# A change to a kernel

A Trainium2 kernel in Tile. Each change is traced through the code before it is run; then its result is given, and at the end why.

## The inputs

From the reference program:

~~~python
D_MODEL = 1024
BATCH = 1
SEQ = 1024
DEPTH = 1
DEC_BATCH = 8
DEC_SEQ = 4
PAST_LEN = 8192
PAGE_SIZE = 128
GDN_HEADS = 4
GDN_DK = 128
GDN_DV = 128
MLSTM_HEADS = 4
MLSTM_DQK = 64
MLSTM_DV = 64
SSD_HEADS = 4
SSD_HEAD_DIM = 64
SSD_GROUPS = 2
SSD_STATE = 128
CONV_WIDTH = 4
FFN_CONV_WIDTH = 3
D_FF = 2816
CHUNK = 64
EPS = 1e-6
GDN_QK = GDN_HEADS * GDN_DK
GDN_V = GDN_HEADS * GDN_DV
MLSTM_QK = MLSTM_HEADS * MLSTM_DQK
MLSTM_V = MLSTM_HEADS * MLSTM_DV
SSD_INNER = SSD_HEADS * SSD_HEAD_DIM
SSD_BC = SSD_GROUPS * SSD_STATE
D_MIX = GDN_V + MLSTM_V + SSD_INNER
CONV_DIM = 2 * GDN_QK + GDN_V + SSD_INNER + 2 * SSD_BC
IN_COLS = CONV_DIM + GDN_V + 2 * GDN_HEADS + 2 * MLSTM_QK + 2 * MLSTM_V + 2 * MLSTM_HEADS + SSD_INNER + SSD_HEADS
CONV_SIZES = (GDN_QK, GDN_QK, GDN_V, SSD_INNER, SSD_BC, SSD_BC)
REST_SIZES = (GDN_V, GDN_HEADS, GDN_HEADS, MLSTM_QK, MLSTM_QK, MLSTM_V, MLSTM_V,
              MLSTM_HEADS, MLSTM_HEADS, SSD_INNER, SSD_HEADS)
~~~

The reference program's inputs, by name, type and shape:

~~~text
x_prompt: float32 [1, 1024, 1024]
x_sample: float32 [8, 4, 1024]
state_conv: float32 [1, 8, 3, 2304]
state_gdn: float32 [1, 8, 4, 128, 128]
state_mlstm_c: float32 [1, 8, 4, 64, 64]
state_mlstm_n: float32 [1, 8, 4, 64]
state_mlstm_m: float32 [1, 8, 4]
state_ssd: float32 [1, 8, 4, 64, 128]
state_ffn_conv: float32 [1, 8, 2, 2816]
norm_mix_pre: float32 [1, 1024]
norm_mix_post: float32 [1, 1024]
norm_ffn_pre: float32 [1, 1024]
norm_ffn_post: float32 [1, 1024]
w_in: float32 [1, 1024, 4116]
conv_w: float32 [1, 4, 2304]
conv_b: float32 [1, 2304]
gdn_a_log: float32 [1, 4]
gdn_dt_bias: float32 [1, 4]
gdn_norm: float32 [1, 128]
mlstm_i_bias: float32 [1, 4]
mlstm_f_bias: float32 [1, 4]
mlstm_norm: float32 [1, 64]
ssd_a_log: float32 [1, 4]
ssd_dt_bias: float32 [1, 4]
ssd_d: float32 [1, 4]
ssd_norm: float32 [1, 256]
w_out: float32 [1, 1024, 1024]
ffn_w_up: float32 [1, 1024, 5632]
ffn_conv_w: float32 [1, 3, 2816]
ffn_conv_b: float32 [1, 2816]
ffn_w_down: float32 [1, 2816, 1024]
~~~

## The kernel

This version passes the check below. Parts that the changes do not touch are left out, as marked.

~~~python
from contextlib import ExitStack, nullcontext
from itertools import chain
import concourse.bass as bass
import concourse.tile as tile
from concourse import mybir
from concourse._compat import with_exitstack
F32 = mybir.dt.float32
F32R = mybir.dt.float32r
AF = mybir.ActivationFunctionType
ALU = mybir.AluOpType
AX = mybir.AxisListType
PSUM = bass.MemoryType.PSUM
DRAM = bass.MemoryType.DRAM
P = 128
D = 1024
SEQ = 1024
DB = 8
DS = 4
NS = DB * DS
T = SEQ + NS
KD = D // P
KH = KD // 2
G = 352
NG = 3
Q = 264
NQ = 4
LASTP = SEQ - (NQ - 1) * Q
PLAIN = 4
AHEAD = 400
NCH = SEQ // P
DFF = 2816
NF = DFF // P
EPS = 1e-6
NEG = -1e30
PARTS = ((0, 1), (1, 6), (6, 10), (10, 14), (14, 18), (18, 22))
SEC = dict(gq=0, gk=512, gv=1024, sx=1536, sb=1792, sc=2048, gg=2304, ga=2816, gb=2820,
           mq=2824, mk=3080, mv=3336, mo=3592, mi=3848, mf=3852, sz=3856, sdt=4112)
UNITS = [("gdn", h, (("gk", h, 4 + h), ("gq", h, h), ("gv", h, 8 + h))) for h in range(4)]
UNITS += [("ssd", g, (("sb", g, 14 + g), ("sc", g, 16 + g), ("sx", g, 12 + g))) for g in range(2)]
UNITS += [("ml", p, (("mk", p, None), ("mq", p, None), ("mv", p, None))) for p in range(2)]
U_GDN, U_SSD, U_ML = 0, 4, 6
U_MIX = 2
GATES = [("gg", h) for h in range(4)] + [("mo", 0), ("mo", 1), ("sz", 0), ("sz", 1)]
FILL = [0, 2, 1, ("mo", 0), 3, 4, ("sz", 0), ("mo", 1), 5, ("sz", 1), 6, 7, ("gg", 0), ("gg", 1), ("gg", 2), ("gg", 3)]
TILE_ORDER = [(s, i) for _, _, ts in UNITS for s, i, _ in ts] + GATES
V_NPRE, V_NPOST, V_FPRE, V_FPOST = 0, 8, 16, 24
V_CW, V_CB = 32, 32 + 72
V_FW, V_FB = 122, 122 + 66
V_GN, V_MN, V_SN = 210, 211, 212
V_BIAS, V_ALOG, V_SGN = 214, 215, 216
V_D = 217
V_DC = 217 + 4
NV = V_DC + 1
FIRST = 1500
WAIT = dict(
    inv4=3140, blocks_in=7470, blocks_out=12000, inv=1760, out=3400, rows=3000, exp=690, gdn_unit=3720,
    norms=2680, kk=3700, scan1=460, scan2=1130, scan3=480, norm=6000, ml_unit=1120, ml_decay=1780, ml_kq=1330,
    ml_kw=1020, ml_scan=1070, ml_post=3000, gate=5000, ssd_x=1540, ssd_b=1170, ssd_decay=4000, ssd_scan=1020,
    ssd_unit=6650, ssd_post=2800, s_decay=3970, state=430, s_hop=2530, outer=760, s_ml=3230, s_out=2100,
    s_norm=6310, rows1=9000, rows2=6960, rows3=8500, f_rows=(20000, 22000, 16000, 12500), f_wait=7000, f_piece=2600,
)
WARM = 8
XB = 4
FIN = 2
RSTD = [(1, 1), (1, 6), (2, 4)]
KS = (4, 5, 6, 7, 0, 1, 2, 3)
B16 = 16
LEVELS = (16, 32)
C_ID = 0
C_NEG = 128
C_LOW = 256
C_LV = C_LOW + 32
C_MH = C_LV + 128 * len(LEVELS)
C_MG = C_MH + 32
C_OB = C_MG + 16
NC_ = C_OB + P // B16
def constants():
    import numpy as np
    c = np.zeros((P, NC_ + 2 * P), np.float32)
    j, i = np.arange(P)[:, None], np.arange(P)[None, :]
    c[:, C_ID:C_ID + P] = np.eye(P)
    c[:, C_NEG:C_NEG + P] = np.where(j <= i, 0.0, NEG)
    c[:, NC_:NC_ + P] = np.where((j <= i) & (j // DS == i // DS), 0.0, NEG)
    c[:, NC_ + P:] = np.where(j < i, -1.0, 0.0)
    x = np.arange(2 * B16)[None, :]
    c[:, C_LOW:C_LOW + 2 * B16] = np.where((j % (2 * B16) // B16 == x // B16) & (j % B16 < x % B16), -1.0, 0.0)
    for n, s in enumerate(LEVELS):
        c[:, C_LV + P * n:C_LV + P * n + P] = ((j // s) % 2 == 1) & (j // (2 * s) == i // (2 * s)) & ((i // s) % 2 == 0)
    c[:, C_OB:C_OB + P // B16] = j // B16 == np.arange(P // B16)[None, :]
    b, h = (j % NS) // DS, j // NS
    x = np.arange(32)[None, :]
    c[:, C_MH:C_MH + 32] = (x // DB == h) & (x % DB == b)
    x = np.arange(16)[None, :]
    c[:, C_MG:C_MG + 16] = (x // DB == h // 2) & (x % DB == b)
    return c
class Weave:
    def __init__(self, before):
        self.before = before
        self.now = 0.0
        self.streams = []
    def add(self, gen, rank):
        self.streams.append([rank, gen, self.now, None])
        self.streams.sort(key=lambda s: s[0])
    def run(self, until):
        while not until():
            free = [s for s in self.streams if s[3] is None or s[3]()]
            s = next((s for s in free if s[2] <= self.now), None)
            if s is None:
                self.now = min(s[2] for s in free)
                continue
            s[3] = None
            try:
                with self.before() if s[0] < 8 else nullcontext():
                    v = next(s[1])
            except StopIteration:
                self.streams.remove(s)
                continue
            s[2] = self.now
            if callable(v):
                s[3] = v
            else:
                s[2] += v
def drain(gen):
    while True:
        try:
            next(gen)
        except StopIteration as e:
            return e.value
class Carve:
    def __init__(self, *parts):
        self.parts = [[p, 0] for p in parts]
    def tile(self, shape, dtype, name=None, bufs=None):
        n = 1
        for d in shape[1:]:
            n *= d
        for q in self.parts:
            p, at = q
            if at + n <= p.shape[1]:
                q[1] = at + n
                t = p[:, at:at + n]
                if len(shape) > 2:
                    names = " ".join("abcd"[:len(shape) - 1])
                    t = t.rearrange(f"p ({names}) -> p {names}",
                                    **{"abcd"[i]: shape[i + 1] for i in range(len(shape) - 1)})
                return t
        raise ValueError(name)
MIX = {("gg", h): h for h in range(4)} | {("mo", p): 4 + p for p in range(2)} | {("sz", g): 6 + g for g in range(2)}
def bc(ap, ax, n):
    a = ap.unsqueeze(ax)
    s = list(a.shape)
    s[ax] = n
    return a.to_broadcast(s)
@with_exitstack
def kernel_body(ctx: ExitStack, tc: tile.TileContext, I, O):
    nc = tc.nc
    weave = Weave(lambda: tc.high_priority(offset=FIRST))
    def mm(out, **kw):
        r = kw["rhs"]
        n = 1
        for d in r.shape[1:]:
            n *= d
        weave.now += max(n, 64) * (1 if r.dtype == F32R else 4) / 2.4
        return nc.tensor.matmul(out, **kw)
    def tr(out, in_, identity):
        weave.now += identity.shape[-1] * 2 / 2.4
        return nc.tensor.transpose(out, in_, identity)
    others = []
    def act(**kw):
        i = nc.scalar.activation(**kw)
        if kw["func"] in (AF.Exp, AF.Tanh, AF.Gelu_apprx_tanh):
            others.append(i)
        return i
    stt = nc.vector.scalar_tensor_tensor
    vtt = nc.vector.tensor_tensor
    vts = nc.vector.tensor_scalar
    gtt = nc.gpsimd.tensor_tensor
    gcopy = nc.gpsimd.tensor_copy
    dma = nc.sync.dma_start
    cst = ctx.enter_context(tc.tile_pool(name="cst", bufs=1))
    low, left, right = ExitStack(), ExitStack(), ExitStack()
    wp = ctx.enter_context(tc.tile_pool(name="wp", bufs=2))
    hnp = low.enter_context(tc.tile_pool(name="hnp", bufs=1))
    mxc = left.enter_context(tc.tile_pool(name="mxc", bufs=1))
    accp = ctx.enter_context(tc.tile_pool(name="accp", bufs=2, space=PSUM))
    sump = ctx.enter_context(tc.tile_pool(name="sump", bufs=1, space=PSUM))
    drp = ctx.enter_context(tc.tile_pool(name="drp", bufs=1, space=DRAM))
    vec = cst.tile([P, NV], F32, name="vec")
    con = mxc.tile([P, NC_], F32, name="con")
    cw2 = mxc.tile([P, 90], F32, name="cw2")
    conv_o = mxc.tile([P, 18, 27], F32, name="conv_o")
    st_conv = mxc.tile([P, 18, 24], F32, name="st_conv")
    ones = cst.tile([P, P], F32, name="ones")
    kons = cst.tile([P, 5], F32, name="kons")
    one1, half, mhalf, epsc = (kons[:, i:i + 1] for i in range(4))
    for ap, x in ((ones, 1.0), (one1, 1.0), (half, 0.5), (mhalf, -0.5), (epsc, EPS)):
        with tc.high_priority(offset=2 * FIRST):
            nc.gpsimd.memset(ap, x)
    ident = con[:, C_ID:C_ID + P]
    def col(v, p=P, p0=0):
        return vec[p0:p0 + p, v:v + 1]
    x1_dram = drp.tile([NQ, P, KD, Q], F32, name="x1_dram")
    hid_dram = drp.tile([NF, P, T], F32, name="hid_dram")
    rows_dram = drp.tile([16, SEQ], F32, name="rows_dram")
    samp_dram = drp.tile([9, 4, NS], F32, name="samp_dram")
    groups = [slice(g * G, (g + 1) * G) for g in range(NG)]
    quarters = [slice(q * Q, (q + 1) * Q) for q in range(NQ)]
    def load_w(src, kk, w=None, parts=None, cuts=1, tt=gtt):
        if w is None:
            w = wp.tile([P, kk, P], F32, name="w", bufs=3)
        wh, wl = parts or [wp.tile([P, kk, P], F32R, name=f"w{x}") for x in "hl"]
        for c in range(cuts):
            ks = slice(kk * c // cuts, kk * (c + 1) // cuts)
            dma(out=w[:, ks], in_=src[:, ks])
            nc.scalar.copy(out=wh[:, ks], in_=w[:, ks])
            tt(out=wl[:, ks], in0=w[:, ks], in1=wh[:, ks].bitcast(F32), op=ALU.subtract)
        return wh, wl
    def dense(pool, w, xs, kk, g, n=G):
        wh, wl = w
        ps = pool.tile([P, 512], F32, name="acc")
        ks = range(kk) if type(kk) is int else kk
        for k in ks:
            xh, xl = xs(k, g)
            mm(ps[:, :n], lhsT=wh[:, k, :], rhs=xh, start=(k == ks[0]), stop=False)
            mm(ps[:, :n], lhsT=wh[:, k, :], rhs=xl, start=False, stop=False)
            mm(ps[:, :n], lhsT=wl[:, k, :], rhs=xh, start=False, stop=(k == ks[-1]))
            yield 0
        return ps
    hw = []
    def hn_operand(k, g):
        return hw[k][:, groups[g]], hw[KD + k][:, groups[g]]
    def halves():
        hw.extend(hnp.tile([P, T], F32R, name=f"h{i}") for i in range(2 * KD))
    rs = [None] * NG
    def new_rs(g):
        rs[g] = mxc.tile([P, G], F32, name=f"rs{g}")
        return rs[g]
    def scaled(out, ps, g, a, b):
        r = rs[g][:, a:b]
        if len(out.shape) == 3:
            ps, r = (t.rearrange("p (b t) -> p b t", t=DS) for t in (ps[:, a:b], r))
        else:
            ps = ps[:, a:b]
        vtt(out=out, in0=ps, in1=r, op=ALU.mult)
    def rstd_of(r, ssum, pool=sump, name="po"):
        n = ssum[0].shape[-1]
        ps = pool.tile([P, 512], F32, name=name)[:, :n]
        for s in ssum:
            mm(ps, lhsT=ones, rhs=s, start=(s is ssum[0]), stop=(s is ssum[-1]))
        r = ps if r is None else r
        log = nc.scalar.activation(out=r, in_=ps, func=AF.Ln, scale=1.0 / D, bias=epsc)
        in_order(log, tables[-1])
        nc.scalar.activation(out=r, in_=r, func=AF.Exp, scale=-0.5)
        return r
    def in_order(later, earlier):
        tc.add_manual_dep(later.ins, earlier.ins.name,
                          mybir.DependencyInfo(mybir.DependencyClass.NoSync, mybir.DependencyReason.DATA),
                          reason="order of the activation tables")
    tables = []
    def log_tables():
        t = nc.scalar.preload_act_table_set("natural_log_exp_and_others")
        for i in others:
            in_order(t, i)
        others.clear()
        tables.append(t)
    def split_scaled(x, k, vcol, g):
        xh, xl = hn_operand(k, g)
        act(out=xh, in_=x, func=AF.Copy, scale=col(vcol + k))
        stt(out=xl, in0=x, scalar=col(vcol + k), in1=xh.bitcast(F32), op0=ALU.mult, op1=ALU.subtract)
    def square_sum(pool, x, ss, k):
        sq = ss[k] if k < len(ss) else pool.tile(list(x.shape), F32, name="sq1", bufs=2)
        act(out=sq, in_=x, func=AF.Square)
        if k == KD - 1 and len(ss) > 1:
            vtt(out=ss[0], in0=ss[0], in1=ss[1], op=ALU.add)
        if k == KD - 1 or k >= len(ss):
            i = k % 2 if k < KD - 1 else 0
            (gtt if len(ss) > 1 and k % 2 == 0 else vtt)(out=ss[i % len(ss)], in0=ss[i % len(ss)], in1=sq, op=ALU.add)
    def sums(pool, name, n=2, w=G):
        return [pool.tile([P, w], F32, name=f"{name}{i}") for i in range(n)]
    order = ExitStack()
    order.enter_context(tc.manual_schedule(engines={mybir.EngineType.PE}))
    with tc.high_priority(offset=2 * FIRST):
        warm = sump.tile([P, 512], F32, name="po")
        for _ in range(WARM):
            nc.tensor.matmul(warm[:, :P], lhsT=ones, rhs=ones, start=True, stop=True)
    log_tables()
    with tc.high_priority(offset=2 * FIRST):
        dma(out=vec, in_=I["vec"])
    n1 = right.enter_context(tc.tile_pool(name="n1", bufs=1, side="right"))
    vts(out=cw2, in0=vec[:, V_CW:V_CW + 90], scalar1=0.5, scalar2=None, op0=ALU.mult)
    with ExitStack() as ph:
        mbp = ph.enter_context(tc.tile_pool(name="mbp", bufs=3, space=PSUM))
        mcp = ph.enter_context(tc.tile_pool(name="mcp", bufs=2, space=PSUM))
        nat = ph.enter_context(tc.tile_pool(name="nat", bufs=1))
        cvp = ph.enter_context(tc.tile_pool(name="cvp", bufs=2))
        unp = ph.enter_context(tc.tile_pool(name="unp", bufs=2))
        ngam = nat.tile([P, NCH, 8], F32, name="ngam")
        neg = nat.tile([P, NCH, 4], F32, name="neg")
        beta = nat.tile([P, NCH, 4], F32, name="beta")
        dtc = nat.tile([P, NCH, 4], F32, name="dtc")
        scol = nat.tile([P, NCH, 4], F32, name="scol")
        em = nat.tile([P, NCH, 4], F32, name="em")
        scl = nat.tile([P, 9], F32, name="scl")
        sneg = nat.tile([P, 8], F32, name="sneg")
        kqG = nat.tile([P, 2, P], F32, name="kqG")
        vG = nat.tile([P, P], F32, name="vG")
        kqM = nat.tile([P, 3, P], F32, name="kqM")
        kqS = nat.tile([P, 3, P], F32, name="kqS")
        nc.gpsimd.memset(kqM, 0.0)
        nc.gpsimd.memset(kqS[:, 2, :], 0.0)
        hgn = kons[:, 4:5]
        def sample_view(ap):
            return ap.rearrange("p (b t) -> p b t", t=DS)
        def tile_w(s, i):
            if (s, i) in early:
                return early.pop((s, i))
            return load_w(I["w_in"][TILE_ORDER.index((s, i))], KD)
        gated = {}
        def gate(s, i, m):
            w = tile_w(s, i)
            room = cvp.tile([P, 1083], F32, name="pre") if s != "mo" else None
            x = room if s == "gg" else mix[m]
            for g in range(NG):
                a, b = g * G, (g + 1) * G
                ps = yield from dense(accp, w, hn_operand, KD, g)
                scaled(x[:, a:b], ps, g, 0, G)
                if s == "mo":
                    act(out=x[:, a:b], in_=x[:, a:b], func=AF.Tanh, scale=0.5)
                    continue
                th = room[:, groups[(g + 1) % NG]]
                act(out=th, in_=x[:, a:b], func=AF.Tanh, scale=0.5)
                n = b
                if s == "gg":
                    n = min(max(512 * min(max(done["outs"] - 2 * i, 0), 2), a), b)
                    gated[i] = b
                    if n < b:
                        stt(out=mix[m][:, n:b], in0=th[:, n - a:], scalar=1.0, in1=x[:, n:b], op0=ALU.add, op1=ALU.mult)
                if n > a:
                    stt(out=x[:, a:n], in0=th[:, :n - a], scalar=1.0, in1=x[:, a:n], op0=ALU.add, op1=ALU.mult)
                    if s == "gg":
                        vtt(out=mix[m][:, a:n], in0=mix[m][:, a:n], in1=x[:, a:n], op=ALU.mult)
        LK = 1084
        def samp(ap):
            return ap[:, 1027:1083].rearrange("p (b s) -> p b s", s=7)[:, :, 0:DS]
        def samples_of(pre):
            return pre[:, 1027:1083].rearrange("p (b s) -> p b s", s=7)
        def conv_in(t, pre=None):
            if pre is None:
                pre = cvp.tile([P, 1083], F32, name="pre")
            nc.gpsimd.memset(pre[:, 0:3], 0.0)
            gcopy(out=samples_of(pre)[:, :, 0:3], in_=st_conv[:, t, :].rearrange("p (b s) -> p b s", s=3))
            return pre
        def conv_scaled(pre, ps, g):
            if g < 2:
                scaled(pre[:, 3 + g * G:3 + (g + 1) * G], ps, g, 0, G)
            else:
                scaled(pre[:, 3 + 2 * G:1027], ps, g, 0, 320)
                scaled(samples_of(pre)[:, :, 3:7], ps, g, 320, 352)
        def conv_tile(s, i, t, y):
            begun = early_pre.pop((s, i), None)
            pre = conv_in(t) if begun is None else begun
            if begun is None:
                w = tile_w(s, i)
            blk = samples_of(pre)
            for g in range(NG):
                if begun is None:
                    ps = yield from dense(accp, w, hn_operand, KD, g)
                    conv_scaled(pre, ps, g)
                else:
                    yield lambda: rows_ln
                a, b = g * G, (g + 1) * G if g < 2 else 1080
                act(out=y[:, a:b], in_=pre[:, a + 3:b + 3], func=AF.Identity, bias=cw2[:, 72 + t:73 + t],
                    scale=cw2[:, 4 * t + 3:4 * t + 4])
                for j in (2, 1, 0):
                    stt(out=y[:, a:b], in0=pre[:, a + j:b + j], scalar=cw2[:, 4 * t + j:4 * t + j + 1], in1=y[:, a:b],
                        op0=ALU.mult, op1=ALU.add)
                if g == 2:
                    gcopy(out=conv_o[:, t, 0:3], in_=pre[:, 1024:1027])
                    gcopy(out=conv_o[:, t, 3:27].rearrange("p (b s) -> p b s", s=3), in_=blk[:, :, 4:7])
                th = act(out=pre[:, a:b], in_=y[:, a:b], func=AF.Tanh)
                if begun is not None:
                    in_order(th, rows_ln[0])
                stt(out=y[:, a:b], in0=pre[:, a:b], scalar=1.0, in1=y[:, a:b], op0=ALU.add, op1=ALU.mult)
        def plain_tile(s, i, y):
            w = tile_w(s, i)
            for g in range(NG):
                ps = yield from dense(accp, w, hn_operand, KD, g)
                if g < 2:
                    scaled(y[:, g * G:(g + 1) * G], ps, g, 0, G)
                else:
                    scaled(y[:, 2 * G:SEQ], ps, g, 0, 320)
                    scaled(samp(y), ps, g, 320, 352)
        unit = {}
        live, have, at = set(), set(), {}
        done = dict(begun=0, gdn=0, outs=0, half=0, sub=0, pres=0, ml=0, mlp=0, ssdp=0)
        def settled(n, t):
            yield lambda: n in have
            yield max(0.0, at[n] + t - weave.now)
        def unit_tiles(u):
            kind, i, ts = UNITS[u]
            if u == U_MIX:
                kq, v = mkq, mv
            else:
                live.add(u)
                kq = unp.tile([P, 2, LK], F32, name="kq")
                v = unp.tile([P, LK], F32, name="v")
            unit[u] = kq, v
            def tile(n, s, ti, t):
                y = v if n == 2 else kq[:, n, :]
                if t is None:
                    yield from plain_tile(s, ti, y)
                else:
                    yield from conv_tile(s, ti, t, y)
                if kind == "gdn":
                    dst = vG if n == 2 else kqG[:, n, :]
                    gcopy(out=sample_view(dst[:, NS * i:NS * i + NS]), in_=samp(y))
                elif kind == "ssd" and n < 2:
                    for q in range(2):
                        h = 2 * i + q
                        gcopy(out=sample_view(kqS[:, n, NS * h:NS * h + NS]), in_=samp(y))
                else:
                    dst = kqM if kind == "ml" else kqS
                    for q in range(2):
                        h = 2 * i + q
                        gcopy(out=sample_view(dst[64 * q:64 * q + 64, n, NS * h:NS * h + NS]),
                              in_=samp(y[64 * q:64 * q + 64]))
                left.remove(n)
            left = [0, 1, 2]
            for n, (s, ti, t) in enumerate(ts):
                if (s, ti) in early_pre:
                    weave.add(tile(n, s, ti, t), 8)
                else:
                    yield from tile(n, s, ti, t)
            yield lambda: not left
        def fill():
            todo = [n for n in FILL if n not in have]
            while todo:
                def can(n):
                    if type(n) is int:
                        return (n == U_MIX and "rows" in have) or (n != U_MIX and len(live) < 2)
                    return "rows" in have and MIX[n] < 5 or done["gdn"] >= 2 * (U_MIX - U_GDN + 1)
                n = next((n for n in todo if can(n)), None)
                if n is None:
                    yield lambda: any(can(n) for n in todo)
                    continue
                todo.remove(n)
                if type(n) is tuple:
                    yield from gate(*n, MIX[n])
                else:
                    yield from unit_tiles(n)
                have.add(n)
                at[n] = weave.now
            have.add("all")
        early, early_pre, rows_ln = {}, {}, []
        def begin(rw):
            pres = [rw.tile([P, 1083], F32, name=x) for x in ("lf", "li")]
            sp = rw.tile([36, T], F32, name="rsp")
            raw = rw.tile([P, T], F32, name="raw")
            def tile_of(t):
                return t[:, :D].rearrange("p (k c) -> p k c", c=P)
            room = unp.tile([P, 2, LK], F32, name="kq")
            whole = [wp.tile([P, KD, P], F32, name="w", bufs=3), tile_of(room[:, 0, :]), tile_of(room[:, 1, :])]
            high = [wp.tile([P, KD, P], F32R, name="wh"), n1.tile([P, KD, P], F32R, name="wh1"),
                    tile_of(unp.tile([P, LK], F32R, name="v"))]
            low = [wp.tile([P, KD, P], F32R, name="wl")] + [n1.tile([P, KD, P], F32R, name=f"wl{i}") for i in (1, 2)]
            ws = list(zip(whole, high, low))
            srcs = [I["w_sm"]] + [I["w_in"][j] for j in range(2)]
            sums_x = []
            banks = [(accp, "acc")] * 2 + [(mbp, "mb")] * 3 + [(mcp, "mc")] * 2 + [(mbp, "mb"), (accp, "acc")]
            def finish(g, ps):
                with tc.high_priority(offset=FIRST):
                    scaled(raw[:, groups[g]], ps[0], g, 0, G)
# ... lines 472 to 478 left out
            for g in range(NG):
# ... lines 480 to 484 left out
                with tc.high_priority(offset=2 * FIRST) if g < 1 else nullcontext():
                    for k0, k1 in ([(0, 1), (1, 2)] if g < 1 else [(0, 2)]) + [(k, k + 2) for k in range(2, KD, 2)]:
                        x = n1.tile([P, 2, G], F32, name="xg", bufs=XB)
# ... lines 488 to 507 left out
                for k in range(KD):
                    xh, xl = hn_operand(k, g)
                    for (w, wh, wl), p in zip(ws, ps):
                        mm(p[:, :G], lhsT=wh[:, k, :], rhs=xh, start=(k == 0), stop=False)
                        mm(p[:, :G], lhsT=wh[:, k, :], rhs=xl, start=False, stop=False)
                        mm(p[:, :G], lhsT=wl[:, k, :], rhs=xh, start=False, stop=(k == KD - 1))
# ... lines 514 to 530 left out
        def small_rows(rw, raw, sp):
# ... lines 532 to 553 left out
            yield WAIT["rows1"]
# ... lines 555 to 606 left out
            yield WAIT["rows2"]
# ... lines 608 to 612 left out
            have.add("rows")
        def sample_rows():
            yield WAIT["rows3"]
# ... lines 616 to 780 left out
        pre, early_gdn = {}, {}
        def gdn_starts(gw):
            for j in range(8):
# ... lines 784 to 786 left out
                E = gw.tile([P, 4, P], F32, name="E", bufs=3)
                ef = E.rearrange("p u c -> p (u c)")
                dma(out=ef, in_=rows_dram[h, ts].partition_broadcast(P))
                yield WAIT["rows"]
# ... lines 791 to 812 left out
        def gdn_blocks(gw, j, kqs, v, E, egl, kw, NT, nk, tq, tmp):
            yield WAIT["kk"]
# ... lines 815 to 831 left out
        def gdn_scans(gw):
            for j in range(8):
# ... lines 834 to 837 left out
                for u in range(4):
# ... lines 839 to 841 left out
                    if u == 0:
                        kqs, egl, QT, kw, tq = pre.pop(j)
                        po = sump.tile([P, 512], F32, name="po").rearrange("p (u d) -> p u d", d=P)
# ... lines 845 to 847 left out
                    else:
# ... lines 849 to 853 left out
                        mm(po[:, u, :], lhsT=kqs[u][:, 1, :], rhs=S, start=True, stop=False)
# ... lines 855 to 868 left out
                    mm(po[:, u, :], lhsT=QT[:, u, :], rhs=P2, start=(S is None), stop=True)
# ... lines 870 to 873 left out
                ps = yield from gdn_out(gw, 4, po, tq)
# ... lines 875 to 955 left out
        def ml_scans(mw, Cb):
            for j in range(4):
# ... lines 958 to 963 left out
                for u in range(4):
# ... lines 965 to 967 left out
                    po = mcp.tile([P, 512], F32, name="mc")[:, :130]
                    for q in range(2):
                        mm(po, lhsT=E[:, q, u, :], rhs=va[:, u, q:q + 2, :], start=(q == 0), stop=(q == 1 and c == 0))
                    if c > 0:
                        mm(po, lhsT=kq[:, 1, tiles[u]], rhs=Cb, start=False, stop=True)
# ... lines 973 to 977 left out
                    num = po.rearrange("p (h d) -> p h d", h=2)
# ... lines 979 to 1002 left out
        def ssd_batch(sw, g, b, Ht, yss):
# ... lines 1004 to 1039 left out
            for u in range(4):
                ps = mbp.tile([P, 512], F32, name="mb")
                mm(ps[:, :P], lhsT=bn[:, u, :], rhs=xw[:, u].rearrange("p h d -> p (h d)"), start=True, stop=True)
                po = mcp.tile([P, 512], F32, name="mc")[:, :256].rearrange("p (h d) -> p h d", h=2)
                xdu = xd[:, u].rearrange("p h d -> p (h d)")
                for q in range(2):
                    mm(po[:, q], lhsT=E[:, q, u, :], rhs=xdu, start=True, stop=(Ht is None))
                    if Ht is not None:
                        mm(po[:, q], lhsT=eg[:, q, u * P:(u + 1) * P], rhs=Ht, start=False, stop=True)
# ... lines 1049 to 1057 left out
                for q in range(2):
                    dr = slice(64 * q, 64 * q + 64)
                    vtt(out=yss[:, u, 128 * g + 64 * q:128 * g + 64 * q + 64], in0=po[:, q, dr],
# ... lines 1061 to 1110 left out
        def sample_gdn(sw):
# ... lines 1112 to 1135 left out
            xs = sw.tile([P, 2, P], F32, name="xs")
            nc.scalar.copy(out=xs, in_=psx)
# ... lines 1138 to 1142 left out
            tr(ps[:, :P], xs[:, 0, :], ident)
# ... lines 1144 to 1154 left out
            mm(ps[:, :P], lhsT=xs[:, 1, :], rhs=ident, start=False, stop=True)
# ... lines 1156 to 1172 left out
            have.add("gdn samples")
        def sample_ml(sw, sx):
# ... lines 1175 to 1237 left out
            yield WAIT["s_norm"]
# ... lines 1239 to 1257 left out
            have.add("ml samples")
        def sample_ssd(sw):
            hs = [sw.tile([P, DB, P], F32, name="hs") for g in range(2)]
            xxs = cvp.tile([P, 1083], F32, name="pre")
# ... lines 1262 to 1319 left out
            have.add("ssd samples")
# ... lines 1321 to 1333 left out
        with tc.tile_pool(name="rw", bufs=1) as rw:
            weave.add(begin(rw), 8)
            weave.add(fill(), 9)
            weave.run(lambda: "rows" in have)
# ... lines 1338 to 1342 left out
        with tc.tile_pool(name="gw", bufs=1) as gw:
# ... lines 1344 to 1349 left out
        with tc.tile_pool(name="sw", bufs=1) as sw:
# ... lines 1351 to 1353 left out
        with tc.tile_pool(name="mw", bufs=1) as mw:
# ... lines 1355 to 1365 left out
        weave.run(lambda: "all" in have)
# ... lines 1367 to 1386 left out
        def product(m, w, q, pool):
            if m == 0:
                sqs[q] = on.tile([P, 2, Q], F32, name="ss", bufs=4)
            ps = yield from dense(pool, w, operand, KS, q, Q)
# ... lines 1391 to 1396 left out
        def finish(q):
            yield lambda: "left" in have if q == 1 else q == 0 or ("x", q - 1) in have
            xs = [new_pre()[:, :KH * Q].rearrange("p (k g) -> p k g", k=KH) if q == 1 else
                  on.tile([P, KH, Q], F32, name=f"x{i}") for i in range(2)]
            for i in range(2):
                dma(out=xs[i], in_=I["xQ"][q][:, KH * i:KH * i + KH])
            if q == 1:
                yield lambda: ("x", 0) in have
            yield WAIT["f_wait"]
# ... lines 1406 to 1409 left out
            for i in range(2):
# ... lines 1411 to 1413 left out
                vtt(out=xs[i], in0=xs[i], in1=m, op=ALU.add)
                dma(out=x1_dram[q, :, ks], in_=xs[i])
                if i == 0:
                    act(out=sx, in_=xs[i], func=AF.Square)
                    vtt(out=sx[:, 0:2], in0=sx[:, 0:2], in1=sx[:, 2:4], op=ALU.add)
                else:
                    for a in (0, 2):
                        act(out=sx[:, 2:4], in_=xs[i][:, a:a + 2], func=AF.Square)
                        vtt(out=s if a else sx[:, 0:2], in0=sx[:, 0:2], in1=sx[:, 2:4], op=ALU.add)
            for k in range(KD):
                act(out=mix[k][:, quarters[q]], in_=xs[k // KH][:, k % KH], func=AF.Copy, scale=col(V_FPRE + k))
            have.add(("x", q))
            yield WAIT["f_rows"][q]
            r = rstd_of(None, [s[:, 0, :], s[:, 1, :]], accp, "acc")
# ... lines 1428 to 1432 left out
            have.add(("normed", q))
        def tile_w(t):
            return t[:, :D].rearrange("p (k c) -> p k c", c=P)
        held = {}
        def hold(m, parts=None):
            held[m] = load_w(I["w_out"][m], KD, parts=parts, tt=vtt if m in (4, 7) else gtt)
        def project_first():
            for m in range(KD):
                with tc.high_priority(offset=300) if m == 1 else nullcontext():
                    w = load_w(I["w_out"][m], KD)
                for q in range(2):
                    yield from product(m, w, q, accp)
# ... lines 1445 to 1452 left out
            for m in range(4):
                yield from product(m, held[m], 2, accp)
            have.add("half")
        def project_last():
# ... lines 1457 to 1472 left out
            have.add("projected")
        onstack = ExitStack()
        on = onstack.enter_context(tc.tile_pool(name="on", bufs=1, side="right"))
        smp_done = lambda: all(x + " samples" in have for x in ("gdn", "ml", "ssd"))
        with tc.tile_pool(name="smp", bufs=1) as smp:
# ... lines 1478 to 1482 left out
            weave.run(lambda: "half" in have and smp_done())
# ... lines 1484 to 1486 left out
    with ExitStack() as ph:
# ... lines 1488 to 1492 left out
        have.add("left")
        def new_n(i, dtype=F32R):
            return fn.tile([P, T], dtype, name=f"n{i}") if i < 11 else hnp.tile([P, T], dtype, name="h12")
        def pieces(u, rooms):
# ... lines 1497 to 1502 left out
            for q in range(2 * u, 2 * u + 2):
                yield lambda: ("normed", q) in have
            vtt(out=B[0][0], in0=B[0][1], in1=B[0][0], op=ALU.subtract)
            yield WAIT["f_piece"] / 2
            vtt(out=B[0][1], in0=B[1][1], in1=B[0][1], op=ALU.subtract)
            yield WAIT["f_piece"] / 2
            vtt(out=B[1][1], in0=B[1][1], in1=B[0][0], op=ALU.subtract)
            split(6, B[1][1])
            yield WAIT["f_piece"]
            split(5, B[0][0])
            yield WAIT["f_piece"]
            split(7, B[0][1])
            yield WAIT["f_piece"]
            vtt(out=B[1][0], in0=B[1][0], in1=B[1][1], op=ALU.subtract)
            if u == 1:
                yield lambda: ("plain", 1) in have
# ... lines 1519 to 1523 left out
        def make_pieces():
            yield lambda: "projected" in have
            yield from pieces(0, {p: [(fn, f"n{2 * i + j}") for j in range(2)] for i, p in enumerate((6, 5, 7, 4))})
            for q in range(NQ):
                yield lambda: ("normed", q) in have
# ... lines 1529 to 1535 left out
            have.add("pieces")
# ... lines 1537 to 1634 left out
        class fast:
# ... lines 1636 to 1660 left out
            def run(self, p, u):
# ... lines 1662 to 1667 left out
                if first:
                    self.banks[u, b] = (accr if b else accp).tile([P, 512], F32, name="acc")[:, :Q]
# ... lines 1670 to 1693 left out
        def up():
            yield lambda: "projected" in have
            pres = [new_pre() for f in range(PLAIN)]
            for q in range(NQ):
                yield lambda: ("normed", q) in have
                for f in range(PLAIN):
                    ps = yield from dense(accr, held["up", f], operand, KD, q, Q)
                    gate_in(pres[f], q, None, ps)
                have.add(("plain", q))
            yield lambda: "pieces" in have
# ... lines 1704 to 1776 left out
        def down(m, w, q, qi, hid):
            nf = len(hid)
            ps = drain(dense(accr, w, lambda k, q: [t[:, quarters[q]] for t in hid[k]], nf, q, Q))
# ... lines 1780 to 1790 left out
        def final(q):
            x = fp.tile([P, KD, Q], F32, name="xf", bufs=2)
            dma(out=x, in_=x1_dram[q])
            r = rstd_of(None, ssum[q], accp, "acc")
# ... lines 1795 to 1839 left out
def pack(inputs):
# ... lines 1841 to 1844 left out
    w["xT"] = xt.T.reshape(KD, P, NG, G).transpose(2, 1, 0, 3)
# ... lines 1846 to 1924 left out
~~~

## The check

Each version is built for the chip and then run in the instruction-level simulator with its race detector on. The run must end, and the outputs must be finite and agree with the reference within bounds. A version can fail by a data race, a semaphore race, a deadlock, NaN or inf, wrong values, a read of memory that it has not written, or a refusal by the build. The simulator fills memory that was never written with NaN and refuses most reads of bytes that still belong to an earlier tile. Tile gives a tile its slot at its first write; tiles of one tag take their slots in the order in which the code first writes them, while other ready work may be reordered; a deadlock over slots is found when the kernel is built.

## Change 1, to the kernel above

~~~diff
--- before.py
+++ after.py
@@ -214,9 +214,9 @@
             nc.scalar.copy(out=wh[:, ks], in_=w[:, ks])
             tt(out=wl[:, ks], in0=w[:, ks], in1=wh[:, ks].bitcast(F32), op=ALU.subtract)
         return wh, wl
-    def dense(pool, w, xs, kk, g, n=G):
+    def dense(pool, w, xs, kk, g, n=G, name="acc"):
         wh, wl = w
-        ps = pool.tile([P, 512], F32, name="acc")
+        ps = pool.tile([P, 512], F32, name=name)
         ks = range(kk) if type(kk) is int else kk
         for k in ks:
             xh, xl = xs(k, g)
@@ -225,6 +225,10 @@
             mm(ps[:, :n], lhsT=wl[:, k, :], rhs=xh, start=False, stop=(k == ks[-1]))
             yield 0
         return ps
+    turn = [0]
+    def mixer_dense(w, g):
+        turn[0] = (turn[0] + 1) % 3 if "rows" in have else 1
+        return dense(accp if turn[0] else sump, w, hn_operand, KD, g, name="acc" if turn[0] else "po")
     hw = []
     def hn_operand(k, g):
         return hw[k][:, groups[g]], hw[KD + k][:, groups[g]]
@@ -321,7 +325,7 @@
             x = room if s == "gg" else mix[m]
             for g in range(NG):
                 a, b = g * G, (g + 1) * G
-                ps = yield from dense(accp, w, hn_operand, KD, g)
+                ps = yield from mixer_dense(w, g)
                 scaled(x[:, a:b], ps, g, 0, G)
                 if s == "mo":
                     act(out=x[:, a:b], in_=x[:, a:b], func=AF.Tanh, scale=0.5)
@@ -363,7 +367,7 @@
             blk = samples_of(pre)
             for g in range(NG):
                 if begun is None:
-                    ps = yield from dense(accp, w, hn_operand, KD, g)
+                    ps = yield from mixer_dense(w, g)
                     conv_scaled(pre, ps, g)
                 else:
                     yield lambda: rows_ln
@@ -383,7 +387,7 @@
         def plain_tile(s, i, y):
             w = tile_w(s, i)
             for g in range(NG):
-                ps = yield from dense(accp, w, hn_operand, KD, g)
+                ps = yield from mixer_dense(w, g)
                 if g < 2:
                     scaled(y[:, g * G:(g + 1) * G], ps, g, 0, G)
                 else:
~~~

### Trace

1. The diff, hunk by hunk.
 - `dense` gains `name="acc"`, and its tile becomes `pool.tile([P, 512], F32, name=name)`.
 - `turn` and `mixer_dense` are new. They choose between `accp`/"acc" and `sump`/"po", using `hn_operand`, `KD` and `n=G`.
 - `gate` calls `mixer_dense(w, g)`, then reads `ps` through `scaled`.
 - `conv_tile` does the same, then `conv_scaled`.
 - `plain_tile` does the same, then `scaled`.
 Pool tags touched: "acc" (two slots) and "po" (one slot).

2. Operands and space.
 - A "po" tile from `dense` is [128, 512] F32, which is 2048 bytes per partition, one bank. `gdn_scans` allocates the same shape under that tag, so the slot does not grow.
 - Banks: accp 2, sump 1, mbp 3, mcp 2, which makes 8 of 8.
 - The matmuls write `ps[:, :352]`, inside one bank. The Trainium skill's PSUM page limits an output to 512 fp32, so 352 is legal.
 - Bits: `start=(k == ks[0])` makes the first matmul clear the bank's bits, and all later ones accumulate. With one holder of the bank at a time this is a proper group.
 - The remaining `dense` callers (`product`, `down`, `up`) keep the default name and are unaffected. This place closes.

3. Names and the time of evaluation.
 - `have` is assigned further down in `kernel_body` (`live, have, at = set(), set(), {}`), before any generator runs. The closure finds it.
 - `turn[0]` is updated when `mixer_dense(w, g)` is called, while `dense` creates its tile at its first `next`. `yield from` starts it at once, so the turn and the tile agree.
 - No other stream can come between them. This closes.

4. The turn by hand.
 - Before "rows" is in `have`, every call sets `turn[0] = 1`, so `accp`/"acc" is used as before.
 - After `have.add("rows")` the values are (1+1)%3 = 2, which is acc; (2+1)%3 = 0, which is sump/"po"; then 1, acc; 2, acc; 0, po.
 - Every third group goes to "po". With NG = 3 groups per tile, each tile computed wholly after rows gives one group to "po".

5. Which groups still run after rows?
 - `weave.run(lambda: "rows" in have)` returns as soon as rows are done, and the `fill` stream remains in `weave.streams`.
 - In `FILL`, unit 2 is allowed only with `"rows" in have`, because `U_MIX` is 2. Unit 3 requires `len(live) < 2`, and "gg" gates 0 to 3 (MIX 0 to 3) follow once "rows" is present.
 - Gates with MIX of 5 or more ask for `done["gdn"] >= 6`.
 - So a large part of the mixer's projections runs while the GDN scans progress. The closing `weave.run(lambda: "all" in have)` fits that.

6. The other holder of "po".
 - In `gdn_scans`, for each of j = 0..7: at `if u == 0:` it does `po = sump.tile([P, 512], F32, name="po")`.
 - Then each u = 0..3 does `mm(po[:, u, :], lhsT=QT[:, u, :], rhs=P2, start=(S is None), stop=True)`, preceded by `mm(po[:, u, :], lhsT=kqs[u][:, 1, :], rhs=S, start=True, stop=False)` when there is a state.
 - After the loop, `ps = yield from gdn_out(gw, 4, po, tq)` receives the tile.
 - The tile is thus live from u = 0 through u = 3 and into `gdn_out`.
 - The yields inside the u loop are in left-out lines. `WAIT` carries scan1=460, scan2=1130 and scan3=480, whose use is not printed.

7. Question: can a `dense` group on "po" be interleaved with that lifetime?
 - `dense` does `yield 0` after each k. One k issues three matmuls of 352 columns at F32R, advancing `weave.now` by 3 × 352 / 2.4 = 440. Eight k give 3520.
 - After each `yield 0`, `Weave.run` takes the first stream by rank with `s[2] <= self.now`. `fill` is rank 9. The streams of rank below 8 run under `self.before()`, the high-priority context, and sort ahead of it.
 - So a scan stream whose timer has passed cuts in between k = 2 and k = 3 of a projection.
 - The cut is symmetric: while a scan waits, `fill` runs its next k. The rank given to `gdn_scans` is in a left-out line, but any stream of rank below 9 cuts in this way.

8. What an interleaving means on the engine.
 - `order.enter_context(tc.manual_schedule(engines={mybir.EngineType.PE}))` fixes TensorE's instructions in the order the weave emits them.
 - Case (a): `dense` holds "po" with k = 0..2 emitted, then the scan emits its first matmul to a new "po" tile. That matmul needs the only slot, which is freed after the last accessor of the `dense` tile: its k = 7 matmul and the `scaled` read behind it. The k = 3..7 matmuls stand later in the same TensorE order. The scan's matmul waits on matmuls queued behind itself.
 - Case (b): the scan holds "po" after u = 0, then `dense` emits its k = 0 matmul. The slot comes free only after the scan's u = 3 matmul and the reader in `gdn_out`, and that matmul stands behind the waiting one.
 - The Trainium skill's tensor-engine page says matmuls start and complete in program order; the only reordering is pulling LDWEIGHTS ahead. Nothing on the engine breaks the cycle.

9. Does something keep them apart?
 - `mixer_dense` tests only `"rows" in have`. It tests neither `done` nor a scan in progress.
 - `fill` limits units by `live`, not by the "po" slot.
 - A condition such as `yield lambda: ...` around the sump tile is absent in the printed `gdn_scans` lines and in `dense`.
 - To avoid every overlap, each 3520-unit group on "po" would have to fall between the end of one `po` and the start of the next, across eight scans and a dozen or more such groups. The weave exists to put projections into the scans' waits, so at least one overlap is close to certain.

10. Would the old placement have met the same problem?
 - On accp/"acc" with two slots, the printed mixer groups all come from the one `fill` stream, one after another, with each `ps` read by `scaled` before the next group. No second stream holds a partial "acc" across them in the printed scan lines.
 - On "po" there are now two interleaved holders and one slot.

11. Other failures.
 - Wrong values from mixed `start` flags would need both tiles in the bank at once, and the slot release forbids that.
 - A bank conflict is likewise ordered by Tile's dependencies. Neither comes first.

12. Weighing. The certain change is a second user of a one-slot tag, held across yields, under a fixed TensorE order. Slots are given at first write, and a cycle over them is found while the kernel is built. The remaining doubt is the unprinted yields inside the scans, and case (a) needs only those of `dense`, which are printed. The forecast is a deadlock over the "po" slot.

Verdict before the run: it deadlocks (chance of passing: 4 in 100).

### Result

The version deadlocked.

~~~text
DeadlockException: Deadlock detected!
Tile h8_6837 (needed by I-6895, InstDMACopy from kernel.py::1119) is waiting for a slot of tag 'h8' (without tag= or offset=, a tile's tag is its name) of pool 'hnp' (bufs=1); all of that tag's slots are held by h8_160.
Tile h9_6838 (needed by I-6896, InstDMACopy from kernel.py::1119) is waiting for a slot of tag 'h9' (without tag= or offset=, a tile's tag is its name) of pool 'hnp' (bufs=1); all of that tag's slots are held by h9_161.
Tile h11_6840 (needed by I-6899, InstDMACopy from kernel.py::1092) is waiting for a slot of tag 'h11' (without tag= or offset=, a tile's tag is its name) of pool 'hnp' (bufs=1); all of that tag's slots are held by h11_163.
Tile E_2279 (needed by I-2280, InstDMACopy from kernel.py::793) is waiting for a slot of tag 'E' (without tag= or offset=, a tile's tag is its name) of pool 'gw' (bufs=3); all of that tag's slots are held by E_1046, E_1299, E_1973.
Tile wh_2565 (needed by I-2568, InstTensorCopy from kernel.py::214) is waiting for a slot of tag 'wh' (without tag= or offset=, a tile's tag is its name) of pool 'wp' (bufs=2); all of that tag's slots are held by wh_1937, wh_2247.
Tile po_1958 (needed by I-1963, InstMatmult from kernel.py::163) is waiting for a slot of tag 'po' (without tag= or offset=, a tile's tag is its name) of pool 'sump' (bufs=1); all of that tag's slots are held by po_1942.
Tile w_3429 (needed by I-3432, InstDMACopy from kernel.py::213) is waiting for a slot of tag 'w' (without tag= or offset=, a tile's tag is its name) of pool 'wp' (bufs=3); all of that tag's slots are held by w_2564, w_2840, w_3172.
Tile H1_2122 (needed by I-2124, InstTensorTensor from kernel.py::704) is waiting for a slot of tag 'H1' (without tag= or offset=, a tile's tag is its name) of pool 'gw' (bufs=1); all of that tag's slots are held by H1_1742.
[cut]
~~~

## Why change 1 failed

Another version passed the same check. Against the failing version:

~~~diff
--- before.py
+++ after.py
@@ -57,7 +57,7 @@
     norms=2680, kk=3700, scan1=460, scan2=1130, scan3=480, norm=6000, ml_unit=1120, ml_decay=1780, ml_kq=1330,
     ml_kw=1020, ml_scan=1070, ml_post=3000, gate=5000, ssd_x=1540, ssd_b=1170, ssd_decay=4000, ssd_scan=1020,
     ssd_unit=6650, ssd_post=2800, s_decay=3970, state=430, s_hop=2530, outer=760, s_ml=3230, s_out=2100,
-    s_norm=6310, rows1=9000, rows2=6960, rows3=8500, f_rows=(20000, 22000, 16000, 12500), f_wait=7000, f_piece=2600,
+    s_norm=6310, rows1=13500, rows2=6960, rows3=8500, f_rows=(20000, 22000, 16000, 12500), f_wait=7000, f_piece=2600,
 )
 WARM = 8
 XB = 4
@@ -214,9 +214,9 @@
             nc.scalar.copy(out=wh[:, ks], in_=w[:, ks])
             tt(out=wl[:, ks], in0=w[:, ks], in1=wh[:, ks].bitcast(F32), op=ALU.subtract)
         return wh, wl
-    def dense(pool, w, xs, kk, g, n=G, name="acc"):
+    def dense(pool, w, xs, kk, g, n=G):
         wh, wl = w
-        ps = pool.tile([P, 512], F32, name=name)
+        ps = pool.tile([P, 512], F32, name="acc")
         ks = range(kk) if type(kk) is int else kk
         for k in ks:
             xh, xl = xs(k, g)
@@ -225,10 +225,6 @@
             mm(ps[:, :n], lhsT=wl[:, k, :], rhs=xh, start=False, stop=(k == ks[-1]))
             yield 0
         return ps
-    turn = [0]
-    def mixer_dense(w, g):
-        turn[0] = (turn[0] + 1) % 3 if "rows" in have else 1
-        return dense(accp if turn[0] else sump, w, hn_operand, KD, g, name="acc" if turn[0] else "po")
     hw = []
     def hn_operand(k, g):
         return hw[k][:, groups[g]], hw[KD + k][:, groups[g]]
@@ -325,7 +321,7 @@
             x = room if s == "gg" else mix[m]
             for g in range(NG):
                 a, b = g * G, (g + 1) * G
-                ps = yield from mixer_dense(w, g)
+                ps = yield from dense(accp, w, hn_operand, KD, g)
                 scaled(x[:, a:b], ps, g, 0, G)
                 if s == "mo":
                     act(out=x[:, a:b], in_=x[:, a:b], func=AF.Tanh, scale=0.5)
@@ -367,7 +363,7 @@
             blk = samples_of(pre)
             for g in range(NG):
                 if begun is None:
-                    ps = yield from mixer_dense(w, g)
+                    ps = yield from dense(accp, w, hn_operand, KD, g)
                     conv_scaled(pre, ps, g)
                 else:
                     yield lambda: rows_ln
@@ -387,7 +383,7 @@
         def plain_tile(s, i, y):
             w = tile_w(s, i)
             for g in range(NG):
-                ps = yield from mixer_dense(w, g)
+                ps = yield from dense(accp, w, hn_operand, KD, g)
                 if g < 2:
                     scaled(y[:, g * G:(g + 1) * G], ps, g, 0, G)
                 else:
~~~

The line that decides the case is "Tile po_1958 (needed by I-1963, InstMatmult ...)" waiting for the one slot of "po", held by po_1942.

`mixer_dense` sends every third projection group after "rows" to `sump`, name "po", whose pool has `bufs=1`. `gdn_scans` keeps a tile of that tag from `if u == 0:` through u = 3 and into `gdn_out`. `dense` does `yield 0` after each k, so the weave can emit a scan's matmuls inside an unfinished group. `tc.manual_schedule(engines={mybir.EngineType.PE})` keeps TensorE in emission order. The waiting matmul then stands ahead of the matmuls, and the reader after them, that would free the slot. That order comes from the code; the slot refusal comes from the message.

Likely po_1942 is a projection and po_1958 a scan: `dense` creates its tile just before its first matmul, while I-1963 comes five ids after 1958. The message does not name the owners. The waits for E, wh, w, H1 and h8, h9, h11 are likely backlog behind it.

The passing kernel has the same scan lines and the same fixed order; there, printed mixer groups used "acc" in `accp`, with two slots. Hunks 2 to 6 restore that: a cure, since the mixer groups no longer take "po" (`warm` and the default of `rstd_of` name it in both versions). Hunk 1 only alters the timing constant `rows1`.

On a chip. The build stops while the instructions are being ordered, so no program exists and nothing reaches a chip.

The trace in hindsight. The forecast was right, and by the true cause. Steps 7 and 8 decided it: a `dense` group cut at `yield 0`, one slot, and a fixed TensorE order. The counts hold: 8 banks, 3 × 352 / 2.4 = 440 per k, 3520 per group, turns 2, 0, 1. 

Step 7 left the rank of `gdn_scans` open, and step 9's "close to certain" was an estimate over unprinted yields. The result settles that at least one overlap on "po" occurs. Case (b) also needs a yield inside the u loop, which is not printed; the ids point, likely, to case (a).

To carry over. When a change sends an interleaved generator's accumulation to a one-slot tag that another stream holds across its own yields, check whether a fixed engine order can put one holder's first write ahead of the other's remaining accesses.
